# A change to a kernel

A Trainium2 kernel in Tile. Each change is traced through the code before it is run; then its result is given, and at the end why.

## The inputs

From the reference program:

~~~python
D_MODEL = 1024
BATCH = 1
SEQ = 512
DEPTH = 2
DEC_BATCH = 8
DEC_SEQ = 8
PAST_LEN = 4096
PAGE_SIZE = 128
N_AB = (DEPTH + 1) // 2
N_CONV = DEPTH // 2
A_HEADS = 8
A_HEAD_DIM = 64
A_WIDTH = A_HEADS * A_HEAD_DIM
DECAY_LORA = 64
AAA_LORA = 64
GATE_LORA = 128
A_PROJ = 3 * A_WIDTH + DECAY_LORA + AAA_LORA + GATE_LORA
A_SPLITS = (A_WIDTH, 2 * A_WIDTH, 3 * A_WIDTH, 3 * A_WIDTH + DECAY_LORA, 3 * A_WIDTH + DECAY_LORA + AAA_LORA)
A_GN_EPS = 64e-5
B_HEADS = 8
B_HEAD_DIM = 64
B_WIDTH = B_HEADS * B_HEAD_DIM
B_PROJ = 4 * B_WIDTH
RET_CHUNK = 128
ROPE_BASE = 10000.0
B_GN_EPS = 1e-5
CONV_W = 3
D_FF = 4 * D_MODEL
LN_EPS = 1e-5
ALPHA = (2.0 * DEPTH) ** 0.25
BETA = (8.0 * DEPTH) ** -0.25
kernel_name = 'hybrid_rwkv7_retnet_shortconv_step'
_first_inputs = setup_inputs
_narrow_inputs = setup_inputs
~~~

The reference program's inputs, by name, type and shape:

~~~text
x_prompt: float32 [1, 512, 1024]
x_sample: float32 [8, 8, 1024]
state_shift: float32 [1, 8, 1792]
state_wkv: float32 [1, 8, 8, 64, 64]
state_ret: float32 [1, 8, 8, 64, 64]
state_conv: float32 [1, 8, 2, 1024]
w_in_ab: float32 [1, 1024, 3840]
mu_a: float32 [1, 1792]
w0: float32 [1, 512]
w2: float32 [1, 64, 512]
a0: float32 [1, 512]
a2: float32 [1, 64, 512]
g2: float32 [1, 128, 512]
k_k: float32 [1, 512]
k_a: float32 [1, 512]
r_k: float32 [1, 8, 64]
lnx_g: float32 [1, 512]
lnx_b: float32 [1, 512]
gn_g: float32 [1, 512]
gn_b: float32 [1, 512]
w_out_ab: float32 [1, 1024, 1024]
w_in_conv: float32 [1, 1024, 3072]
conv_w: float32 [1, 3, 1024]
w_out_conv: float32 [1, 1024, 1024]
ln1_g: float32 [2, 1024]
ln1_b: float32 [2, 1024]
ln2_g: float32 [2, 1024]
ln2_b: float32 [2, 1024]
w_up: float32 [2, 1024, 4096]
w_down: float32 [2, 4096, 1024]
~~~

## The kernel

This version passes the check below. Parts that the changes do not touch are left out, as marked.

~~~python
import copy
from contextlib import ExitStack
import numpy as np
import concourse.bacc as bacc
import concourse.bass as bass
import concourse.tile as tile
from concourse import mybir
from concourse.bass_utils import run_bass_kernel_spmd
F32 = mybir.dt.float32
F32R = mybir.dt.float32r
AF = mybir.ActivationFunctionType
ALU = mybir.AluOpType
PSUM = bass.MemoryType.PSUM
P = 128
NT = 576
# ... lines 16 to 19 left out
class Trunk:
# ... lines 21 to 59 left out
    def parts(self, hi, lo, src):
        n = src.shape[1]
        c = self.chunk if len(src.shape) == 3 and n > 4 else n
        for i in range(0, n, c):
            s = slice(i, i + c)
            a = self.nc.scalar.copy(hi[:, s], src[:, s])
            b = self.nc.vector.tensor_tensor(out=lo[:, s], in0=src[:, s], in1=hi[:, s].bitcast(F32), op=ALU.subtract)
# ... lines 67 to 72 left out
    def ensure_(self, u, half=False):
        nc = self.nc
        u = min(u, self.nu - 1)
        while self.done <= u:
            if self.done in self.pairs:
# ... lines 78 to 81 left out
                for _ in self.half: pass
# ... lines 83 to 127 left out
    def mm(self, acc, u, k, x, g, first, last):
        s = slice(g * GN, (g + 1) * GN)
# ... lines 130 to 135 left out
    def gemm(self, u0, n, x, evac, head=0, tail=0, after=None, early=False, far=0):
# ... lines 137 to 142 left out
        for i, (js, g) in enumerate(slots):
# ... lines 144 to 152 left out
            accs = [self.p_acc.tile([P, GN], F32, tag="acc", name="acc") for _ in js]
# ... lines 154 to 161 left out
    def gemm7(self, u, x7, evac):
        for _ in self.steps7(u, x7, evac): pass
    def steps7(self, u, x7, evac, begun=False):
# ... lines 165 to 169 left out
        l, r = slice(0, GN), slice(GN, NT)
# ... lines 171 to 177 left out
        V, G = nc.vector, nc.gpsimd
        nc.scalar.copy(s1, product(0))
# ... lines 180 to 184 left out
        nc.scalar.copy(s5, product(3))
        add(V, u3, product(4), ta[:, r])
        add(G, ta[:, r], ta[:, r], s5)
        add(V, ta[:, r], product(5), ta[:, r])
        evac(0, ta)
        add(G, tb[:, r], u3, s5)
# ... lines 191 to 202 left out
    def ln_add(self, st, m, g, r, a, first):
        nc, cf = self.nc, self.cfg[st['n'], g]
        V, G = nc.vector, nc.gpsimd
        st[g, m] = r
        if m == 0:
# ... lines 208 to 214 left out
            nc.scalar.copy(c, ps)
            for x in range(KT):
                t = st['x'][x][:, g * GN:(g + 1) * GN]
                e = G if x in cf['pg'] else V
# ... lines 219 to 224 left out
        self.ln_sum(st, 's', m, g, r, cf['ds'], cf['sv'])
        t = self.p_tmp.tile([P, GN], F32, tag="t", name="lt", bufs=self.tb)
# ... lines 227 to 247 left out
    def ln_finish(self, st, g, par, out, last=False):
# ... lines 249 to 252 left out
        nc.scalar.copy(mn, mean)
# ... lines 254 to 301 left out
def consts():
# ... lines 303 to 308 left out
    d['ident'] = np.eye(128)
# ... lines 310 to 334 left out
    d['cd'] = np.exp(lg[hp] * 128.0)
    d['cds'] = np.exp(lg[hp] * 8.0)
    n1 = ('ident', 'id64', 'ob', 'ob2', 'st_p', 'in_p', 'st_s', 'in_s', 'ob16', 'cu', 'cus', 'bm')
# ... lines 338 to 340 left out
    for names in (n1, n2, [k for k in d if k not in n1 + n2]):
        o, cols = {}, 0
        for k in names:
            o[k] = (cols, d[k].shape[1])
            cols += d[k].shape[1]
# ... lines 346 to 357 left out
SCB = 4
# ... lines 359 to 362 left out
def beside(*gens):
    t, now = [[0.0, i, g] for i, g in enumerate(gens)], 0.0
# ... lines 365 to 373 left out
class Mixers:
# ... lines 375 to 377 left out
        self.bufs = {'hd': 2, 'e': 4, 'kr': 2, 'w6': 1}
# ... lines 379 to 381 left out
    def ld_consts(self):
# ... lines 383 to 385 left out
        self.C = {k: t[:, o:o + w] for k, (o, w) in self.coff[0].items()}
        po, pn = par_off()
        self.par = {k: self.T.par[:, o:o + w] for k, (o, w) in po.items()}
        lw = self.c.tile([P, 3, 512], F32, name='lw')
        nc.gpsimd.dma_start(lw, self.io['lw'])
        self.w2, self.a2, self.g2 = lw[:, 0], lw[:, 1], lw[:, 2]
        self.sho = self.c.tile([P, 14, 9], F32, name='sho')
        nc.gpsimd.dma_start(self.sho[:, :, 1:9], self.io['sh0'])
        self.ha0 = self.c.tile([P, 4], F32, name='ha0')
        self.omm = self.c.tile([P, 14], F32, name='omm')
        self.hka = self.c.tile([P, 4], F32, name='hka')
        self.omka = self.c.tile([P, 4], F32, name='omka')
        V = nc.vector
        V.tensor_scalar(out=self.ha0, in0=self.par['a0'], scalar1=0.5, scalar2=None, op0=ALU.mult)
        V.tensor_scalar(out=self.omm, in0=self.par['mu'], scalar1=-1.0, scalar2=1.0, op0=ALU.mult, op1=ALU.add)
        V.tensor_scalar(out=self.hka, in0=self.par['ka'], scalar1=0.5, scalar2=None, op0=ALU.mult)
        V.tensor_scalar(out=self.omka, in0=self.par['ka'], scalar1=-0.5, scalar2=1.0, op0=ALU.mult, op1=ALU.add)
    def ld_consts2(self):
        nc = self.nc
        cs = [self.e('kr'), self.e('kr')]
        for t, (o, w) in zip(cs, self.coff[1].values()):
            nc.scalar.dma_start(t, self.io['cst2'][:, o:o + w])
        t = self.m.tile([P, 9, 3, 64], F32, tag='b3', name='cst3', bufs=1).rearrange('p a b c -> p (a b c)')
        nc.scalar.dma_start(t[:, 0:self.io['cst3'].shape[1]], self.io['cst3'])
        self.C.update(cos=cs[0], sin=cs[1])
        self.C.update({k: t[:, o:o + w] for k, (o, w) in self.coff[2].items()})
    def new_set(self, pool, i):
        self.ls = pool.tile([P, 9, 3, 64], F32, name=f'la{i}')
        self.la, self.sv = self.ls[:, :, 0:2], self.ls[:, :, 2]
        self.lr = pool.tile([P, 2, 9, 2, 64], F32, name=f'lr{i}')
        self.uv = pool.tile([P, 2, 9, 64], F32, name=f'uv{i}')
        self.y8 = pool.tile([P, 64], F32, name=f'ye{i}')
        self.la8 = pool.tile([P, 2, 64], F32, name=f'lae{i}')
        self.sv8 = pool.tile([P, 2, 64], F32, name=f'sve{i}')
        self.os = pool.tile([P, 64], F32, name=f'os{i}')
    def act(self, *a, **k):
        self.tabled.append(self.nc.scalar.activation(*a, **k))
    def mxt(self):
        return self.mx.tile([P, 512], F32, tag='mx', name='mx')
# ... lines 425 to 435 stand in the diff
        accs = []
        for g in range(2):
            acc = self.acc2.tile([P, GN], F32, tag='acc2', name='acc2')
            for k in range(KT):
                T.mm(acc, u, k, self.xs, g, k == 0, k == KT - 1)
            accs.append(acc)
            yield g, acc
        del T.split[u]
    def shift(self, u, m, dst):
        nc = self.nc
        mu, om = self.par['mu'][:, m:m + 1], self.omm[:, m:m + 1]
        for g, acc in self.proj(u):
            nc.scalar.activation(dst[:, GN * g:GN * (g + 1)], acc, AF.Copy, scale=om)
            if g == 0:
                last = self.m.tile([P, 1], F32, tag='last', name='last', bufs=2)
                nc.scalar.copy(last, acc[:, GN - 1:GN])
                nc.vector.scalar_tensor_tensor(out=dst[:, 1:GN], in0=acc[:, 0:GN - 1], scalar=mu, in1=dst[:, 1:GN], op0=ALU.mult, op1=ALU.add)
                continue
            nc.vector.scalar_tensor_tensor(out=dst[:, GN:GN + 1], in0=last, scalar=mu, in1=dst[:, GN:GN + 1], op0=ALU.mult, op1=ALU.add)
            nc.vector.scalar_tensor_tensor(out=dst[:, GN + 1:512], in0=acc[:, 0:511 - GN], scalar=mu, in1=dst[:, GN + 1:512], op0=ALU.mult, op1=ALU.add)
            a3 = acc[:, 512 - GN:576 - GN].rearrange('p (b t) -> p b t', b=8)
            d3 = dst[:, 512:576].rearrange('p (b t) -> p b t', b=8)
            nc.vector.scalar_tensor_tensor(out=d3[:, :, 1:8], in0=a3[:, :, 0:7], scalar=mu, in1=d3[:, :, 1:8], op0=ALU.mult, op1=ALU.add)
            nc.vector.scalar_tensor_tensor(out=d3[:, :, 0], in0=self.sho[:, m, 1:9], scalar=mu, in1=d3[:, :, 0], op0=ALU.mult, op1=ALU.add)
            nc.scalar.copy(self.sho[:, m], acc[:, 511 - GN::8])
    def lora(self, u):
        nc = self.nc
        self.lt, self.tw, self.gd = self.e('lt'), self.e('tw'), self.e('gd')
        self.shift(u, 12, self.lt)
        nc.gpsimd.memset(self.tw[64:128], 1.0)
        self.act(self.tw[0:64], self.lt[0:64], AF.Tanh)
# ... lines 467 to 470 left out
    def bmm(self, lhsT, rhs, w=NT):
        r = []
        for o in range(0, w, GN):
            n = min(GN, w - o)
            ps = self.mxt()[:, 0:n]
            self.nc.tensor.matmul(ps, lhsT=lhsT, rhs=rhs[:, o:o + n], start=True, stop=True)
            r.append((slice(o, o + n), ps))
        return r
    def rsqrt(self, v):
        V, n = self.nc.vector, v.shape[-1]
        y = self.m.tile([P, n], F32, tag='rsy', name='rsy', bufs=2)
        a = self.m.tile([P, n], F32, tag='rsa', name='rsa', bufs=2)
        V.tensor_scalar(out=y.bitcast(I32), in0=v.bitcast(I32), scalar1=-0.5, scalar2=float(0x5f3759df), op0=ALU.mult, op1=ALU.add)
# ... lines 484 to 505 left out
    def reloadA(self, p):
# ... lines 507 to 509 left out
        vt = self.m.tile([P, 64 + NT], F32, tag='v', name='v', bufs=2)
        self.nc.gpsimd.memset(vt[:, 0:64], 0.0)
        self.nc.sync.dma_start(vt[:, 64:], self.sp[f'vA{p}'])
        return k, r, vt
    def pre(self, p, k, r, vt):
        nc, par, C = self.nc, self.par, self.C
        V, A, G = nc.vector, nc.scalar, nc.gpsimd
        m = self.m
        pc = slice(p, p + 1)
        cols = slice(128 * p, 128 * (p + 1))
        v = vt[:, 64:]
        c9 = lambda t_: t_.rearrange('p (c t) -> p c t', c=9)
        b8 = lambda t_: t_.rearrange('p (b t) -> p b t', b=8)
        Pv = self.e()
        Pi = m.tile([P, 592], F32, tag='pi', name='pi', bufs=1)
        Pp, Ps = Pi[:, 0:520].rearrange('p (c t) -> p c t', t=65), Pi[:, 520:592].rearrange('p (b t) -> p b t', t=9)
        G.memset(Pp[:, :, 0], 1.0)
        G.memset(Ps[:, :, 0], 1.0)
        a = self.e()
        kn = self.e()
        def decay():
            z = self.mxt()
            for j in range(4):
                nc.tensor.matmul(z[:, 128 * j:128 * (j + 1)], lhsT=self.tw[:, 128 * j:128 * (j + 1)], rhs=self.w2[:, cols], start=True, stop=True)
            zs = self.mxt()[0:64, 0:128]
            nc.tensor.matmul(zs, lhsT=self.tw[:, 512:576], rhs=self.w2[:, cols], start=True, stop=True)
            s = self.e('w6', 640)
            self.act(s[:, 0:512], z, AF.Tanh, scale=0.5)
            self.act(s[0:64, 512:640], zs, AF.Tanh, scale=0.5)
            V.tensor_scalar(out=s[:, 0:512], in0=s[:, 0:512], scalar1=1.0, scalar2=None, op0=ALU.add)
            V.tensor_scalar(out=s[0:64, 512:640], in0=s[0:64, 512:640], scalar1=1.0, scalar2=None, op0=ALU.add)
            yield 4
            cm = self.mxt()
            for j in range(4):
                nc.tensor.matmul(cm[:, 128 * j:128 * (j + 1)], lhsT=s[:, 128 * j:128 * (j + 1)], rhs=C['cu'], start=True, stop=True)
            self.act(Pp[:, :, 1:65], cm.rearrange('p (c t) -> p c t', c=8), AF.Exp, scale=-0.5 * EC)
            self.act(Pv[:, 0:512], cm, AF.Exp, scale=0.5 * EC)
            yield 4
            cs = self.mxt()[:, 0:64]
            nc.tensor.matmul(cs, lhsT=s[0:64, 512:640], rhs=C['cus'][0:64], start=True, stop=True)
# ... lines 550 to 556 stand in the diff
            A.activation(kn, k, AF.Square, scale=par['kk'][:, pc])
            ss = m.tile([P, 10], F32, tag='ss', name='ss', bufs=2)
            G.memset(ss, 1.0)
            sp = self.mxt()
            for w in range(5):
                n = 128 if w < 4 else 64
                nc.tensor.matmul(sp[0:n, 2 * w:2 * w + 2], lhsT=kn[:, 128 * w:128 * w + n], rhs=C['ob2'], start=True, stop=True)
            V.tensor_scalar(out=ss[:, 0:8], in0=sp[:, 0:8], scalar1=1e-24, scalar2=None, op0=ALU.max)
            V.tensor_scalar(out=ss[0:64, 8:10], in0=sp[0:64, 8:10], scalar1=1e-24, scalar2=None, op0=ALU.max)
            yield 3
            self.rsqrt(ss)
            yield 3
            rb = self.e('rb', 640)
            G.tensor_copy(rb.rearrange('p (w t) -> p w t', t=64), ss[:, :, None].to_broadcast([P, 10, 64]))
            yield 2
            rp = self.mxt()
            for w in range(4):
                nc.tensor.transpose(rp[:, 128 * w:128 * (w + 1)], rb[:, 128 * w:128 * (w + 1)], C['ident'])
            rq = self.mxt()[:, 0:64]
            nc.tensor.transpose(rq, rb[0:64, 512:640], C['ident'][0:64, 0:64])
            V.scalar_tensor_tensor(out=kn[:, 0:512], in0=k[:, 0:512], scalar=par['kk'][:, pc], in1=rp, op0=ALU.mult, op1=ALU.mult)
            V.scalar_tensor_tensor(out=kn[:, 512:576], in0=k[:, 512:576], scalar=par['kk'][:, pc], in1=rq, op0=ALU.mult, op1=ALU.mult)
            yield 1
        yield from beside(knorm(), decay())
        yield 1, 'b3'
        yield 1, 'set' + str(p % 2)
        b3 = m.tile([P, 9, 3, 64], F32, tag='b3', name='b3', bufs=1)
        la = self.la
        hr = (slice(0, 64), slice(64, 128))
        V.scalar_tensor_tensor(out=la[:, 0:8, 0], in0=Pp[:, :, 0:64], scalar=-1.0, in1=c9(kn)[:, 0:8], op0=ALU.mult, op1=ALU.mult)
        V.scalar_tensor_tensor(out=b8(la[:, 8, 0]), in0=Ps[:, :, 0:8], scalar=-1.0, in1=b8(kn[:, 512:576]), op0=ALU.mult, op1=ALU.mult)
        V.scalar_tensor_tensor(out=kn, in0=a, scalar=1.0, in1=kn, op0=ALU.add, op1=ALU.mult)
        for h in range(2):
            q = hr[h]
            V.scalar_tensor_tensor(out=b3[q, :, 2 * h], in0=c9(kn)[q], scalar=0.5, in1=c9(Pv)[q], op0=ALU.mult, op1=ALU.mult)
        yield 3
        A.activation(a, a, AF.Identity, scale=self.hka[:, pc], bias=self.omka[:, pc])
        G.tensor_tensor(out=k, in0=k, in1=a, op=ALU.mult)
        V.tensor_tensor(out=b3[:, :, 1], in0=c9(k), in1=c9(Pv), op=ALU.mult)
        V.tensor_tensor(out=la[:, 0:8, 1], in0=c9(r)[:, 0:8], in1=Pp[:, :, 1:65], op=ALU.mult)
        V.tensor_tensor(out=b8(la[:, 8, 1]), in0=b8(r[:, 512:576]), in1=Ps[:, :, 1:9], op=ALU.mult)
        yield 3
        pcl = m.tile([P, 16], F32, tag='pcl', name='pcl', bufs=2)
        G.tensor_copy(pcl[:, 0:8], Pp[:, :, 64])
        G.tensor_copy(pcl[:, 8:16], Ps[:, :, 8])
        V.scalar_tensor_tensor(out=k, in0=r, scalar=par['rk'][:, pc], in1=k, op0=ALU.mult, op1=ALU.mult)
        return la, b3, pcl
    def bonus(self, p, k, v):
        y = self.y[p] = self.e(f'y{p % 2}')
        for sl, ps in self.bmm(self.C['ob'], k):
            self.nc.vector.tensor_tensor(out=y[:, sl], in0=ps, in1=v[:, sl], op=ALU.mult)
        yield 3
    def stage(self, p, la, b3, pcl, vt):
        nc, C = self.nc, self.C
        V, A, G = nc.vector, nc.scalar, nc.gpsimd
        m = self.m
        hr = (slice(0, 64), slice(64, 128))
        lp = m.tile([P, 2, 9, 64], F32, tag='lp', name='lp', bufs=2)
        lr, sv, uv = self.lr, self.sv, self.uv
        for cc, st, inn in ((range(0, 4), 'st_p', 'in_p'), (range(4, 8), 'st_p', 'in_p'), (range(8, 9), 'st_s', 'in_s')):
# ... lines 617 to 627 stand in the diff
        for h in range(2):
            q = hr[h]
            G.tensor_tensor(out=b3[q, 0:8, h:h + 2], in0=b3[q, 0:8, h:h + 2],
                            in1=pcl[q, 0:8, None, None].to_broadcast([64, 8, 2, 64]), op=ALU.mult)
            b8 = b3[q, 8, h:h + 2].rearrange('p s (c t) -> p s c t', c=8)
            G.tensor_tensor(out=b8, in0=b8, in1=pcl[q, None, 8:16, None].to_broadcast([64, 2, 8, 8]), op=ALU.mult)
        d1 = self.dr.tile([8, 9, 16, 16], F32, tag='d1', name='d1', bufs=4)
        d2 = self.dr.tile([2, 8, 9, 16, 16], F32, tag='d2', name='d2', bufs=4)
        S = nc.sync
        for hb in range(8):
# ... lines 638 to 652 stand in the diff
            n = 4 if w0 < 7 else 2
            ps = self.mxt().rearrange('p (i t) -> p i t', i=4)
            for i in range(n):
                w = w0 + i
                k = 128 if w < 8 else 64
                nc.tensor.transpose(ps[0:k, i], vt[:, 64 + 64 * w:64 + 64 * w + k], C['ident'])
            lo = max(w0, 0)
            A.copy(uv[0:64, 1, lo:w0 + n], ps[0:64, lo - w0:n, 64:128])
            n0 = min(n, 8 - w0)
            A.copy(uv[64:128, 0, w0 + 1:w0 + 1 + n0], ps[64:128, 0:n0, 0:64])
        for h in range(2):
            o = hr[1 - h]
            G.tensor_copy(self.la8[o, h], lp[o, h, 8])
            G.tensor_copy(self.sv8[o, h], uv[o, h, 8])
        self.done.append(p)
        yield SD[5]
        ps = self.mxt().rearrange('p (c t) -> p c t', c=8)
        for c in range(8):
            for q in hr:
                self.tr(ps[q, c], la[q, c, 0], q)
        px = self.mxt().rearrange('p (c t) -> p c t', c=8)
        for c in range(8):
            for h in range(2):
                o = hr[1 - h]
                nc.tensor.matmul(px[hr[h], c], lhsT=lp[o, h, c], rhs=uv[o, h, c], start=True, stop=True)
        A.copy(la[:, 0:8, 0], ps)
        V.tensor_copy(sv[:, 0:8], px)
        yield 2
        return lp, lr, sv, uv, d1, d2
    def inverse(self, p, lp, d1, d2):
        nc, C = self.nc, self.C
        V, A, G = nc.vector, nc.scalar, nc.gpsimd
        m = self.m
        S = nc.sync
        hr = (slice(0, 64), slice(64, 128))
# ... lines 688 to 691 left out
        X = m.tile([P, 512], F32, tag='tt', name='X', bufs=1)[0:72, 0:256]
        S.dma_start(LX, d1.rearrange('b c s t -> (b c) (s t)'))
# ... lines 694 to 696 left out
        G.tensor_copy(XT.rearrange('p (j t) -> p j t', j=16), X.rearrange('p (t j) -> p j t', j=16))
        for i, (x, t0) in enumerate(((X, self.T0), (XT, self.Y0))):
            S.dma_start(d2[i].rearrange('b c s t -> (b c) (s t)'), x)
            for hb in range(8):
                h, b = divmod(hb, 4)
                S.dma_start(t0[16 * hb:16 * hb + 16, :, h, 16 * b:16 * b + 16], d2[i, hb, 0:8 + i].rearrange('c s t -> s c t'))
        lm = m.tile([P, 512], F32, tag='tt', name='lm', bufs=1).rearrange('p (c t) -> p c t', c=8)
        for h, q in enumerate(hr):
            G.tensor_tensor(out=lm[q], in0=lp[q, h, 0:8], in1=C['ob16'][q, None, :].to_broadcast([64, 8, 64]), op=ALU.mult)
            A.copy(self.lro[q], self.lr[q, h, 0:8])
        yield VT[3]
        bd = lambda x, c: x[:, c].rearrange('p h t -> p (h t)')
        ps = self.mxt().rearrange('p (i t) -> p i t', i=8)
        for c in range(8):
            nc.tensor.matmul(ps[:, c], lhsT=bd(self.T0, c), rhs=lm[:, c], start=True, stop=True)
        for h, q in enumerate(hr):
            A.copy(self.mb[q, :, h], ps[q])
        for h, q in enumerate(hr):
            G.tensor_copy(self.y8[q], self.Y0[q, 8, h])
# ... lines 716 to 718 left out
        for n in range(4):
            for j in range(0, 8, 4):
                ps = self.mxt().rearrange('p (i x t) -> p i x t', i=4, x=2)
                for i in range(4):
                    nc.tensor.matmul(ps[:, i], lhsT=bd(self.mb if n < 3 else self.Y0, j + i), rhs=v[:, j + i], start=True, stop=True)
                cs = slice(j, j + 4)
                if n < 3:
                    V.tensor_tensor(out=self.vv[:, cs], in0=ps, in1=rhs[:, cs], op=ALU.add)
                else:
                    for h, q in enumerate(hr):
                        A.copy(self.mb[q, cs, h], ps[q, :, 0])
                        V.tensor_copy(self.uv[q, h, cs], ps[q, :, 1])
# ... lines 731 to 733 left out
        V, nb = self.nc.vector, 16
# ... lines 735 to 750 left out
    def scan(self, p, pcl, lp):
        nc, C = self.nc, self.C
        V, A, G = nc.vector, nc.scalar, nc.gpsimd
        la, lr, sv, uv = self.la, self.lr, self.sv, self.uv
        hr = (slice(0, 64), slice(64, 128))
        S, m = self.wkvo[:, p], self.m
        f8 = lambda: self.mxt().rearrange('p (c t) -> p c t', c=8)
        G.tensor_tensor(out=la[:, 0:8, 0], in0=C['id64'][:, None, :].to_broadcast([P, 8, 64]), in1=pcl[:, 0:8, None].to_broadcast([P, 8, 64]), op=ALU.mult)
        for j in range(0, 8, 4):
            ps = self.mxt().rearrange('p (c x t) -> p c x t', c=4, x=2)
            for i in range(4):
                nc.tensor.matmul(ps[:, i], lhsT=self.mb[:, j + i].rearrange('p h t -> p (h t)'), rhs=self.lro[:, j + i], start=True, stop=True)
            d = la[:, j:j + 4]
            V.tensor_tensor(out=d, in0=ps, in1=d, op=ALU.add)
        yield -1, 'inv'
        yield SD[1]
        ps = f8()
        for c in range(8):
            for h in range(2):
                nc.tensor.matmul(ps[hr[h], c], lhsT=lr[:, h, c, 0], rhs=uv[:, h, c], start=True, stop=True)
        A.copy(sv[:, 1:8], ps[:, 0:7])
        A.copy(S, ps[:, 7])
        yield SD[2]
        yield 1, 'ch'
        ch = self.pc.tile([P, 512], F32, tag='ch', name='ch', bufs=1).rearrange('p (c t) -> p c t', c=8)
        for c in range(1, 8):
            for q in hr:
                nc.tensor.matmul(ch[q, c], lhsT=la[q, c, 0], rhs=sv[q, c], start=True, stop=True)
            d = sv[:, c + 1] if c < 7 else S
            V.tensor_tensor(out=d, in0=ch[:, c], in1=d, op=ALU.add)
            yield SD[3]
        yield -1, 'ch'
        yield 1, 'po'
# ... lines 784 to 792 stand in the diff
        nc, C = self.nc, self.C
        V, A, G = nc.vector, nc.scalar, nc.gpsimd
        la, lr, uv, ot = self.la, self.lr, self.uv, self.os
        la8, sv8 = self.la8, self.sv8
        m = self.m
        hr = (slice(0, 64), slice(64, 128))
        yield 1, 's0'
        s0 = m.tile([P, 8, 64], F32, tag='s0', name='s0', bufs=1)
        nc.gpsimd.dma_start(s0, self.io['wkv0'][:, p])
        yield 3
        u0 = self.mxt()[:, 0:128].rearrange('p (b x t) -> p b x t', b=8, x=2)
        for b in range(8):
            for h in range(2):
                q = hr[h]
                nc.tensor.matmul(u0[q, b], lhsT=s0[q, b], rhs=la[q, 8, :, 8 * b:8 * b + 8], start=True, stop=True)
        A.copy(ot.rearrange('p (b t) -> p b t', b=8), u0[:, :, 1])
        for h in range(2):
            q = hr[h]
            A.copy(la8[q, h].rearrange('p (b t) -> p b t', b=8), u0[q, :, 0])
            G.tensor_copy(sv8[q, h], C['id64'][q])
        yield 4
        X = self.mxt()[:, 0:64]
        for h in range(2):
            nc.tensor.matmul(X[hr[h]], lhsT=la8[:, h], rhs=sv8[:, h], start=True, stop=True)
        xs = m.tile([P, 64], F32, tag='rot', name='x8', bufs=2)
        A.copy(xs, X)
        U = self.mxt()[:, 0:64]
        for h in range(2):
            nc.tensor.matmul(U[hr[h]], lhsT=self.y8[hr[h]], rhs=xs[hr[h]], start=True, stop=True)
        A.copy(uv[hr[0], 0, 8], U[hr[0]])
        V.tensor_copy(uv[hr[1], 1, 8], U[hr[1]])
        yield 4
        O = self.mxt()[:, 0:64]
        for h in range(2):
            nc.tensor.matmul(O[hr[h]], lhsT=uv[:, h, 8], rhs=lr[:, h, 8, 1], start=True, stop=True)
        V.tensor_tensor(out=ot, in0=O, in1=ot, op=ALU.add)
# ... lines 829 to 839 stand in the diff
        nc.sync.dma_start(self.outs['swkv'][:, p], s0)
        yield -1, 's0'
        yield 4
    def hnorm(self, po, oT, eps, gam, bet, lock):
        nc, C = self.nc, self.C
        V, A, G = nc.vector, nc.scalar, nc.gpsimd
        m = self.m
        dt = self.e('hd', 640)
        d = dt.rearrange('p (w h t) -> p w h t', w=5, h=2)
        d3 = dt.rearrange('p (w t) -> p w t', w=10)
        sm = m.tile([P, 10], F32, tag='hs', name='hs', bufs=3)
        pb = self.mxt()[0:64, 0:128].rearrange('p (h t) -> p h t', h=2)
        nc.tensor.transpose(pb.rearrange('p h t -> p (h t)'), oT, C['ident'])
        G.memset(sm, 0.0)
        G.memset(d[64:128, 4], 0.0)
        p8 = po.rearrange('p w h t -> p (w h) t')
        V.tensor_reduce(out=sm[:, 0:8], in_=p8, axis=AX.X, op=ALU.add)
        V.tensor_reduce(out=sm[0:64, 8:10], in_=pb, axis=AX.X, op=ALU.add)
        V.tensor_scalar(out=sm, in0=sm, scalar1=1.0 / 64, scalar2=None, op0=ALU.mult)
        V.tensor_tensor(out=d3[:, 0:8], in0=p8, in1=sm[:, 0:8, None].to_broadcast([P, 8, 64]), op=ALU.subtract)
        V.tensor_tensor(out=d[0:64, 4], in0=pb, in1=sm[0:64, 8:10, None].to_broadcast([64, 2, 64]), op=ALU.subtract)
        yield HD[0]
        A.activation(p8, d3[:, 0:8], AF.Square)
        A.activation(pb, d[0:64, 4], AF.Square)
        vr = m.tile([P, 10], F32, tag='hs', name='hv', bufs=3)
        G.memset(vr, 0.0)
        V.tensor_reduce(out=vr[:, 0:8], in_=p8, axis=AX.X, op=ALU.add)
        V.tensor_reduce(out=vr[0:64, 8:10], in_=pb, axis=AX.X, op=ALU.add)
        V.tensor_scalar(out=vr, in0=vr, scalar1=1.0 / 64, scalar2=eps, op0=ALU.mult, op1=ALU.add)
        for l in lock: yield -1, l
        yield HD[1]
        self.rsqrt(vr)
        yield HD[2]
        V.tensor_tensor(out=d3, in0=d3, in1=vr[:, :, None].to_broadcast([P, 10, 64]), op=ALU.mult)
        yield 1
        ps = self.mxt()
        for w in range(4):
            nc.tensor.transpose(ps[:, 128 * w:128 * (w + 1)], d[:, w].rearrange('p h t -> p (h t)'), C['ident'])
        pb = self.mxt()[:, 0:64]
        nc.tensor.transpose(pb, d[0:64, 4].rearrange('p h t -> p (h t)'), C['ident'][0:64, 0:64])
# ... lines 880 to 882 left out
    def ya(self, p, po):
        nc, par, C = self.nc, self.par, self.C
        V, A, G = nc.vector, nc.scalar, nc.gpsimd
        m = self.m
        pc = slice(p, p + 1)
        hr = (slice(0, 64), slice(64, 128))
# ... lines 889 to 891 left out
        pb = self.mxt()[:, 0:64]
        for q in hr:
            self.tr(pb[q], self.os[q], q)
        V.tensor_reduce(out=sm[:, 0:8], in_=po, axis=AX.X, op=ALU.add)
        V.tensor_reduce(out=sm[:, 8:9], in_=pb, axis=AX.X, op=ALU.add)
        V.tensor_scalar(out=sm, in0=sm, scalar1=1.0 / 64, scalar2=None, op0=ALU.mult)
        V.tensor_tensor(out=d[:, 0:8], in0=po, in1=sm[:, 0:8, None].to_broadcast([P, 8, 64]), op=ALU.subtract)
        V.tensor_scalar(out=d[:, 8], in0=pb, scalar1=sm[:, 8:9], scalar2=None, op0=ALU.subtract)
        yield HD[0]
        A.activation(po, d[:, 0:8], AF.Square)
        A.activation(pb, d[:, 8], AF.Square)
        vr = m.tile([P, 10], F32, tag='hs', name='hv', bufs=3)[:, 0:9]
        V.tensor_reduce(out=vr[:, 0:8], in_=po, axis=AX.X, op=ALU.add)
        V.tensor_reduce(out=vr[:, 8:9], in_=pb, axis=AX.X, op=ALU.add)
        V.tensor_scalar(out=vr, in0=vr, scalar1=1.0 / 64, scalar2=A_EPS, op0=ALU.mult, op1=ALU.add)
        yield -1, 'po'
# ... lines 908 to 911 left out
        V.tensor_tensor(out=d, in0=d, in1=vr[:, :, None].to_broadcast([P, 9, 64]), op=ALU.mult)
        yield 1
        ps = self.mxt()
        for c in range(8):
            for q in hr:
                self.tr(ps[q, 64 * c:64 * c + 64], d[q, c], q)
        pb = self.mxt()[:, 0:64]
        for q in hr:
# ... lines 920 to 924 left out
        V.tensor_tensor(out=y, in0=dt, in1=y, op=ALU.add)
        for sl, ps in self.bmm(self.g2[:, 128 * p:128 * (p + 1)], self.gd):
            V.tensor_tensor(out=y[:, sl], in0=ps, in1=y[:, sl], op=ALU.mult)
# ... lines 928 to 930 left out
    def spill(self, u, name):
        t = self.e('stg')
        for g, acc in self.proj(u):
            self.nc.scalar.copy(t[:, GN * g:GN * (g + 1)], acc)
# ... lines 935 to 937 left out
    def ret_front(self, p):
        nc, C = self.nc, self.C
        V, A, G = nc.vector, nc.scalar, nc.gpsimd
# ... lines 941 to 945 left out
        vt = self.m.tile([P, 640], F32, tag='v', name='rvt', bufs=2)
        kt = self.e(('rb', 'w6')[p % 2], 640)
        if p < 2: self.y[4 + p] = self.e(('lt', 'tw')[p])
        g = self.y[4 + p]
        nc.sync.dma_start(g, self.sp[f'g{p}'])
        for nm, t in (('q', vt), ('k', kt)):
# ... lines 952 to 954 left out
        for x, t in zip(xs, (vt, kt)):
            V.tensor_tensor(out=t[:, 0:NT], in0=t[:, 0:NT], in1=C['sin'], op=ALU.mult)
            G.tensor_tensor(out=x, in0=x, in1=C['cos'], op=ALU.mult)
            V.tensor_tensor(out=x, in0=x, in1=t[:, 0:NT], op=ALU.add)
            yield 2
        self.act(vt[:, 0:NT], g, AF.Tanh, scale=0.5)
        v = kt[:, 0:NT]
        nc.sync.dma_start(v, self.sp[f'v{p}'])
        V.scalar_tensor_tensor(out=g, in0=vt[:, 0:NT], scalar=1.0, in1=g, op0=ALU.add, op1=ALU.mult)
        vt = vt.rearrange('p (c t) -> p c t', c=5)
        for x, nm in zip(xs, ('qd', 'kd')):
            c = C[nm][:, 128 * p:128 * (p + 1)]
            x4 = x[:, 0:512].rearrange('p (c t) -> p c t', c=4)
            G.tensor_tensor(out=x4, in0=x4, in1=c[:, None, :].to_broadcast([P, 4, 128]), op=ALU.mult)
            x8 = x[:, 512:576].rearrange('p (c t) -> p c t', c=8)
            G.tensor_tensor(out=x8, in0=x8, in1=c[:, None, 0:8].to_broadcast([P, 8, 8]), op=ALU.mult)
        yield 3
        kt = kt.rearrange('p (c t) -> p c t', c=5)
        lg = log_gamma()
        for src, dst, kd in ((v, vt, 0), (xs[1], kt, 1)):
            ps = self.mxt().rearrange('p (c t) -> p c t', c=4)
            for c in range(4):
                nc.tensor.transpose(ps[:, c], src[:, 128 * c:128 * (c + 1)], C['ident'])
            pq = self.mxt()[0:64, 0:128]
            nc.tensor.transpose(pq, src[:, 512:576], C['ident'])
            if kd:
                for h in range(2):
                    g = lg[2 * p + h]
                    A.activation(dst[:, 0:4, 64 * h:64 * h + 64], ps[:, :, 64 * h:64 * h + 64], AF.Copy, scale=float(np.exp(128 * g)))
                    A.activation(dst[0:64, 4, 64 * h:64 * h + 64], pq[:, 64 * h:64 * h + 64], AF.Copy, scale=float(np.exp(8 * g)))
            else:
                A.copy(dst[:, 0:4], ps)
                A.copy(dst[0:64, 4], pq)
            yield 2
        return xs + [vt, kt]
    def ret_back(self, p, q, k, vt, kt):
        nc, C, par = self.nc, self.C, self.par
# ... lines 992 to 1007 stand in the diff
            yield 2
        lk = ('ch', 'po')[p % 2]
        yield 1, lk
# ... lines 1011 to 1032 stand in the diff
                ps = self.mxt()[0:64, 0:64]
                nc.tensor.matmul(ps, lhsT=k[hr[h], 512:576], rhs=q[hr[h], 512:576], start=True, stop=True)
# ... lines 1035 to 1042 stand in the diff
            for h in range(2):
                nc.tensor.matmul(ps[hr[h]], lhsT=vt[0:64, 4, 64 * h:64 * h + 64], rhs=ss[:, h], start=True, stop=True)
            V.tensor_tensor(out=ot, in0=ot, in1=ps, op=ALU.add)
            yield 3
# ... lines 1047 to 1057 stand in the diff
        yield from beside(scan(), sample(), state())
        dn = yield from self.hnorm(po, ot, B_EPS, par['gng'][:, p:p + 1], par['gnb'][:, p:p + 1], (lk,))
        y = self.y[4 + p]
        V.scalar_tensor_tensor(out=y, in0=y, scalar=0.5, in1=dn, op0=ALU.mult, op1=ALU.mult)
        self.done.append(f'ret{p}')
def set_na(a, b):
    global SEQ, PROJ
    B = [('B', p, j) for p in range(4) for j in range(4)]
    s = lambda p: [('S', p, j) for j in range(3)]
    SEQ = [('A', 0, j) for j in range(3)] + s(1) + B[:a] + s(2) + B[a:a + b] + s(3) + B[a + b:]
    PROJ = [{'B': (14, 18, 22, 26)}.get(k, (4, 0, 8, 0))[j] + p for k, p, j in SEQ]
set_na(4, 1)
def wtile(w):
    K, M = w.shape
    return w.reshape(K // 1024, 8, 128, M // 128, 128).transpose(0, 3, 2, 1, 4).reshape(-1, 128, 1024)
def col(v):
    return v.reshape(-1, 128).T
def prep(inp):
    c = np.ascontiguousarray
    X = np.concatenate([inp['x_prompt'].reshape(512, 1024), inp['x_sample'].reshape(64, 1024)])
    d = {}
    d['x'] = X.T.reshape(8, 128, 576).transpose(1, 0, 2)
    t = wtile(inp['w_in_ab'][0])
    order = [12, 13]
    order += PROJ
    ws = [t[order], wtile(inp['w_out_ab'][0])]
    def mlp(l):
        up = wtile(inp['w_up'][l]); dn = wtile(inp['w_down'][l]).reshape(4, 8, 128, 1024)
        for q in range(4): ws.extend([up[8*q:8*q+8], dn[q]])
    mlp(0)
    t = wtile(inp['w_in_conv'][0])
# ... lines 1089 to 1097 left out
    lw[1, 64:] = inp['a2'][0]
# ... lines 1099 to 1152 left out
def drive(tc, *gens):
# ... lines 1154 to 1157 left out
    tc.cur_priority = base + max(p for _, p in SCHEDULE) + 10000
CFG = {(n, g): dict(ds=() if n else tuple(range(8)), dq=() if n else tuple(range(8)), sv=(7,), qv=(7,), pg=(1, 2, 3, 4, 5, 6, 7), mulv=(0, 3, 6), affv=()) for n in range(4) for g in range(2)}
# ... lines 1160 to 1168 left out
class Wout:
# ... lines 1170 to 1173 left out
    def weights(self, m, k0, n, keep=False):
# ... lines 1175 to 1177 left out
        self.nc.scalar.copy(hi, t)
# ... lines 1179 to 1182 left out
    def part(self, ks, first):
        nc, T = self.nc, self.T
        h = {}
        for i, k in enumerate(ks):
# ... lines 1187 to 1191 left out
            nc.scalar.copy(h[k][0], y)
            nc.gpsimd.tensor_tensor(out=h[k][1], in0=y, in1=h[k][0].bitcast(F32), op=ALU.subtract)
            yield 1
        for m in range(8):
            accs = [self.acc.tile([P, GN], F32, tag='wa', name='wa') for _ in range(2)]
            for j in range(0, len(ks), 2):
                n = min(2, len(ks) - j)
                hi, lo = self.weights(m, ks[j], n)
                for g, a in enumerate(accs):
                    for x in range(n):
                        T.mm3(a, hi[:, P * x:P * (x + 1)], lo[:, P * x:P * (x + 1)], *[c[:, GN * g:GN * (g + 1)] for c in h[ks[j + x]]], j + x == 0, j + x == len(ks) - 1)
            for g, a in enumerate(accs):
# ... lines 1204 to 1211 left out
def build(tc, i, o, coff):
    nc = tc.nc
    T = Trunk(tc, i['w'], ahead=2)
    with ExitStack() as es:
# ... lines 1216 to 1223 left out
        with ExitStack() as s1:
            M = Mixers(T, i, o, coff)
# ... lines 1226 to 1252 left out
            M1 = copy.copy(M)
            M1.new_set(sets, 1)
            T.ensure(0)
            for k in range(KT):
                t = (M, M1)[k // 4].lr.rearrange('p a b c d -> p (a b c d)')[:, NT * (k % 4):NT * (k % 4 + 1)]
                (nc.gpsimd if k % 2 else nc.scalar).dma_start(t, i['x'][:, k])
                nc.scalar.copy(M.xs[k][0], t)
# ... lines 1260 to 1262 left out
            MB = copy.copy(M)
            for n in ('ls', 'la', 'lr', 'sv', 'uv', 'y8', 'la8', 'sv8', 'os'):
                setattr(MB, n, getattr(M1, n))
            R = copy.copy(M)
            R.reto = R.m.tile([P, 4, 64], F32, name='reto', bufs=1)
            B0, B1 = copy.copy(M), copy.copy(MB)
            B0.mx = B1.mx = mxb
            se = ExitStack()
            def projs():
                for n, (kind, p, j) in enumerate(SEQ):
                    if kind == 'A':
                        M.proj_A(p, j, 2 + n)
                    elif kind == 'S':
# ... lines 1276 to 1291 left out
            def pres():
                for p in range(4):
                    X = (M, MB)[p % 2]
                    yield lambda: p < 2 or p - 2 in M.done
                    if p < 1:
                        yield lambda: len(M.ready) > p
                        k, r, vt = M.ready[p]
                    else:
                        yield lambda: f'A2{p}' in M.sp
                        k, r, vt = M.reloadA(p)
                    pr[p] = (yield from X.pre(p, k, r, vt)) + (vt,)
                    if p > 1: yield lambda: f'ya{p - 2}' in M.done
                    yield from X.bonus(p, k, vt[:, 64:])
                    M.done.append(f'bonus{p}')
            def stages():
                for p in range(4):
                    yield lambda: p in pr
                    la, b3, pcl, vt = pr[p]
                    st[p] = (pcl, (yield from (M, MB)[p % 2].stage(p, la, b3, pcl, vt)))
            pr = {}
            def back(p):
                X = (B0, B1)[p % 2]
                yield lambda: p in st
                pcl, (lp, lr, sv, uv, d1, d2) = st[p]
                yield from X.inverse(p, lp, d1, d2)
                M.done.append(f'inv{p}')
                po = yield from X.scan(p, pcl, lp)
                yield lambda: f'sam{p}' in M.done
                yield lambda: f'bonus{p}' in M.done
                yield from X.ya(p, po)
# ... lines 1322 to 1336 left out
            def wout():
                for n, (ks, ns) in enumerate(WP):
# ... lines 1339 to 1346 left out
            RF = copy.copy(R)
# ... lines 1348 to 1350 left out
            nc.sync.dma_start(o['pret'], R.reto)
            ss.close()
            se.close()
        with ExitStack() as s2:
# ... lines 1355 to 1375 left out
            nc.scalar.copy(T.hs[7][0], W.y[7])
# ... lines 1377 to 1383 left out
def trunk(T, es, par, i, o, w7, opened):
# ... lines 1385 to 1387 left out
    po, _ = par_off()
    const = es.enter_context(tc.tile_pool(name='cc', bufs=1))
    sc = const.tile([P, 8, 8, 2], F32, name='sc'); nc.gpsimd.dma_start(sc, i['sconv'])
    so = const.tile([P, 8, 9, 2], F32, name='so')
    cw = par[:, po['cw'][0]:po['cw'][0] + 24].rearrange('p (j m) -> p j m', j=3)
    gs = [slice(0, GN), slice(GN, NT)]
    b3 = lambda a: a.rearrange('p (b t) -> p b t', b=8)
    tmp = lambda n: pt.tile([P, GN], F32, tag='t', name=n, bufs=T.tb)
    cut = lambda pair, s: (pair[0][:, s], pair[1][:, s])
    def lnpar(n):
        b = par[:, po['ln'][0] + 16 * n:po['ln'][0] + 16 * n + 16]
        return b[:, 0:8], b[:, 8:16]
    def split(dst, src):
        T.parts(*dst, src)
# ... lines 1402 to 1406 left out
    def sums():
        for k in range(4):
            ts = [T.wide('ts').rearrange('p (a b) -> p a b', a=2) for _ in range(2)]
            t = lambda n: ts[n // 2][:, n % 2]
            (el, er), (ol, or_) = [[x[2 * k + j][:, s] for s in gs] for j in range(2)]
            for n, (a, b) in enumerate(((er, el), (or_, t(0)), (or_, er), (ol, t(1)))):
# ... lines 1413 to 1455 left out
    for g in range(2):
        for m, (hi, lo) in enumerate(w7):
# ... lines 1458 to 1473 left out
    def padded(k):
        u = T.wide('ue', 594)
        nc.gpsimd.memset(u[:, 0:2], 0.0)
        nc.gpsimd.tensor_copy(b3(u[:, 514:594])[:, :, 0:2], sc[:, k])
        return u
    def keep(u, k):
        nc.gpsimd.tensor_copy(so[:, k, 0], u[:, 512:514])
        nc.gpsimd.tensor_copy(so[:, k, 1:9], b3(u[:, 514:594])[:, :, 8:10])
    mul = lambda e, o, p, q: e.tensor_tensor(out=o, in0=p, in1=q, op=ALU.mult)
    def evac_in(j, g, a):
        i_, w = divmod(j, 3)
        V = nc.vector
        if w == 0:
            t = tmp('cg'); nc.scalar.copy(t, a); cgt[g] = t
        elif w == 1:
# ... lines 1489 to 1491 left out
            else:
                u = ue[i_]
                mul(V, u[:, 290:514], a[:, 0:224], cgt[1][:, 0:224])
                mul(V, b3(u[:, 514:594])[:, :, 2:10], b3(a[:, 224:288]), b3(cgt[1][:, 224:288]))
# ... lines 1496 to 1500 left out
        else:
# ... lines 1502 to 1505 left out
            else:
                mul(V, t[:, 0:224], a[:, 0:224], c[:, 288:512])
                mul(V, b3(t[:, 224:288]), b3(a[:, 224:288]), b3(c[:, 512:592])[:, :, 2:10])
            split(cut(hs[i_], gs[g]), t)
    def evac_in7(k0, w):
        def f(j, t):
# ... lines 1512 to 1515 left out
            elif w == 1:
                u = padded(k)
                mul(nc.gpsimd, u[:, 2:514], t[:, 0:512], cgt[j][:, 0:512])
                mul(nc.gpsimd, b3(u[:, 514:594])[:, :, 2:10], b3(t[:, 512:576]), b3(cgt[j][:, 512:576]))
# ... lines 1520 to 1522 left out
            else:
                c = cv[j]
                mul(V, t[:, 0:512], t[:, 0:512], c[:, 0:512])
                mul(V, b3(t[:, 512:576]), b3(t[:, 512:576]), b3(c[:, 512:592])[:, :, 2:10])
# ... lines 1527 to 1544 left out
~~~

## The check

Each version is built for the chip and then run in the instruction-level simulator with its race detector on. The run must end, and the outputs must be finite and agree with the reference within bounds. A version can fail by a data race, a semaphore race, a deadlock, NaN or inf, wrong values, a read of memory that it has not written, or a refusal by the build. The simulator fills memory that was never written with NaN and refuses most reads of bytes that still belong to an earlier tile. Tile gives a tile its slot at its first write; tiles of one tag take their slots in the order in which the code first writes them, while other ready work may be reordered; a deadlock over slots is found when the kernel is built.

## Change 1, to the kernel above

~~~diff
--- before.py
+++ after.py
@@ -425,11 +425,7 @@
     def e(self, tag='e', w=NT):
         return self.m.tile([P, w], F32, tag=tag, name=tag, bufs=self.bufs.get(tag, 1))
     def tr(self, out, src, q):
-        i = self.C['ident'][q, q]
-        if q.start:
-            self.nc.tensor.matmul(out, lhsT=src, rhs=i, start=True, stop=True)
-        else:
-            self.nc.tensor.transpose(out, src, i)
+        self.nc.tensor.matmul(out, lhsT=src, rhs=self.C['ident'][q, q], start=True, stop=True)
     def proj(self, u):
         T = self.T
         T.ensure(min(u + T.ahead, 29))
@@ -550,7 +546,7 @@
             self.act(Ps[:, :, 1:9], cs.rearrange('p (b t) -> p b t', b=8), AF.Exp, scale=-0.5 * EC)
             self.act(Pv[:, 512:576], cs, AF.Exp, scale=0.5 * EC)
             yield 2
-            for sl, ps in self.bmm(self.a2[64:128, cols], self.lt[64:128]):
+            for sl, ps in self.bmm(self.a2[:, cols], self.lt):
                 self.act(a[:, sl], ps, AF.Tanh, scale=0.5, bias=self.ha0[:, pc])
             yield 2
         def knorm():
@@ -617,11 +613,11 @@
             n = len(cc)
             cs = slice(cc[0], cc[0] + n)
             bc = lambda mk: mk[:, None, :].to_broadcast([P, n, 64])
-            for h in range(2):
-                q, o = hr[h], hr[1 - h]
-                ps = self.mxt()[:, 0:128 * n].rearrange('p (i x t) -> p i x t', i=n, x=2)
-                for i, c in enumerate(cc):
-                    nc.tensor.matmul(ps[:, i], lhsT=b3[q, c, h:h + 2].rearrange('p s t -> p (s t)'), rhs=la[q, c], start=True, stop=True)
+            both = [self.mxt()[:, 0:128 * n].rearrange('p (i x t) -> p i x t', i=n, x=2) for _ in range(2)]
+            for i, c in enumerate(cc):
+                for h, q in enumerate(hr):
+                    nc.tensor.matmul(both[h][:, i], lhsT=b3[q, c, h:h + 2].rearrange('p s t -> p (s t)'), rhs=la[q, c], start=True, stop=True)
+            for h, ps in enumerate(both):
                 V.tensor_tensor(out=lp[:, h, cs], in0=ps[:, :, 0], in1=bc(C[st]), op=ALU.mult)
                 V.tensor_tensor(out=lr[:, h, cs, 1], in0=ps[:, :, 1], in1=bc(C[inn]), op=ALU.mult)
             yield VT[0]
@@ -638,15 +634,15 @@
             b = hb % 4
             S.dma_start(d1[hb].rearrange('c s t -> s c t'), lp[16 * hb:16 * hb + 16, hb // 4, :, 16 * b:16 * b + 16])
         yield 1
-        for h in range(2):
-            q = hr[h]
-            ps = self.mxt().rearrange('p (i t) -> p i t', i=8)
-            for c in range(8):
-                nc.tensor.transpose(ps[:, c], b3[q, c, h:h + 2].rearrange('p s t -> p (s t)'), C['ident'][q, q])
-            A.copy(lr[:, h, 0:8, 0], ps)
-            ps = self.mxt()[:, 0:64]
-            nc.tensor.transpose(ps, b3[q, 8, h:h + 2].rearrange('p s t -> p (s t)'), C['ident'][q, q])
-            A.copy(lr[:, h, 8, 0], ps)
+        both = [self.mxt().rearrange('p (i t) -> p i t', i=8) for _ in range(2)]
+        for c in range(8):
+            for h, q in enumerate(hr):
+                nc.tensor.transpose(both[h][:, c], b3[q, c, h:h + 2].rearrange('p s t -> p (s t)'), C['ident'][q, q])
+        for h in range(2): A.copy(lr[:, h, 0:8, 0], both[h])
+        both = [self.mxt()[:, 0:64] for _ in range(2)]
+        for h, q in enumerate(hr):
+            nc.tensor.transpose(both[h], b3[q, 8, h:h + 2].rearrange('p s t -> p (s t)'), C['ident'][q, q])
+        for h in range(2): A.copy(lr[:, h, 8, 0], both[h])
         yield -1, 'b3'
         yield 2
         for w0 in (-1, 3, 7):
@@ -784,9 +780,10 @@
         po = self.pc.tile([P, 512], F32, tag='po', name='po', bufs=1).rearrange('p (c t) -> p c t', c=8)
         for c in range(8):
             for h, q in enumerate(hr):
-                nc.tensor.matmul(po[q, c], lhsT=lr[:, h, c, 1], rhs=uv[:, h, c], start=True, stop=c == 0)
-                if c:
-                    nc.tensor.matmul(po[q, c], lhsT=la[q, c, 1], rhs=sv[q, c], start=False, stop=True)
+                nc.tensor.matmul(po[q, c], lhsT=lr[:, h, c, 1], rhs=uv[:, h, c], start=True, stop=True)
+        for c in range(1, 8):
+            for q in hr:
+                nc.tensor.matmul(po[q, c], lhsT=la[q, c, 1], rhs=sv[q, c], start=False, stop=True, skip_group_check=True)
         yield SD[4]
         return po
     def sample(self, p, pcl):
@@ -829,11 +826,12 @@
         self.done.append(f'sam{p}')
         yield 1
         sp = self.mxt().rearrange('p (b t) -> p b t', b=8)
-        for h in range(2):
-            km = m.tile([P, 512], F32, tag='sc', name='km', bufs=SCB).rearrange('p (c t) -> p c t', c=8)
+        kms = [m.tile([P, 512], F32, tag='sc', name='km', bufs=SCB).rearrange('p (c t) -> p c t', c=8) for _ in range(2)]
+        for h, km in enumerate(kms):
             G.tensor_tensor(out=km, in0=lr[:, h, 8, 0][:, None, :].to_broadcast([P, 8, 64]),
                             in1=C['bm'][:, :, None].to_broadcast([P, 8, 64]), op=ALU.mult)
-            for b in range(8):
+        for b in range(8):
+            for h, km in enumerate(kms):
                 nc.tensor.matmul(sp[hr[h], b], lhsT=km[:, b], rhs=uv[:, h, 8], start=True, stop=True)
         G.tensor_tensor(out=s0, in0=s0, in1=pcl[:, 8:16, None].to_broadcast([P, 8, 64]), op=ALU.mult)
         V.tensor_tensor(out=s0, in0=s0, in1=sp, op=ALU.add)
@@ -992,16 +990,18 @@
         V, A, G = nc.vector, nc.scalar, nc.gpsimd
         m = self.m
         hr = (slice(0, 64), slice(64, 128))
-        s0 = m.tile([P, 592], F32, tag='pi', name='rs0', bufs=1)[:, 0:512].rearrange('p (b t) -> p b t', b=8)
+        t = m.tile([P, 592], F32, tag='pi', name='rs0', bufs=1)
+        s0, S2 = t[:, 0:512].rearrange('p (b t) -> p b t', b=8), t[:, 512:576]
         nc.sync.dma_start(s0, self.io['ret0'][:, p])
         S = m.tile([P, 2, 64], F32, tag='rS', name='rS', bufs=2)
-        G.memset(S, 0.0)
+        S = [S[:, 0], S[:, 1], S2, self.reto[:, p]]
         scs = []
-        for h in range(2):
-            ps = self.mxt().rearrange('p (c t) -> p c t', c=4)
-            for c in range(4):
-                cs = slice(128 * c, 128 * (c + 1))
+        both = [self.mxt().rearrange('p (c t) -> p c t', c=4) for _ in range(2)]
+        for c in range(4):
+            cs = slice(128 * c, 128 * (c + 1))
+            for h, ps in enumerate(both):
                 nc.tensor.matmul(ps[:, c], lhsT=k[hr[h], cs], rhs=q[hr[h], cs], start=True, stop=True)
+        for ps in both:
             sc = m.tile([P, 512], F32, tag='sc', name='sc', bufs=SCB).rearrange('p (c t) -> p c t', c=4)
             V.tensor_tensor(out=sc, in0=ps, in1=C['cz'][:, None, :].to_broadcast([P, 4, 128]), op=ALU.mult)
             scs.append(sc)
@@ -1011,22 +1011,25 @@
         po = self.pc.tile([P, 512], F32, tag=lk, name='rpo', bufs=1).rearrange('p (c h t) -> p c h t', c=4, h=2)
         ot = m.tile([P, 64], F32, tag='rot', name='rot', bufs=2)
         def scan():
+            ps = self.mxt()[:, 0:256].rearrange('p (c t) -> p c t', c=4)
             for c in range(4):
-                cs = slice(128 * c, 128 * (c + 1))
-                if c:
-                    nc.tensor.matmul(po[:, c].rearrange('p h t -> p (h t)'), lhsT=q[:, cs], rhs=S.rearrange('p h t -> p (h t)'), start=True, stop=False)
                 for h in range(2):
-                    nc.tensor.matmul(po[:, c, h], lhsT=scs[h][:, c], rhs=vt[:, c, 64 * h:64 * h + 64], start=(c == 0), stop=(c == 0 or h == 1))
-                ps = self.mxt()[:, 0:64]
+                    nc.tensor.matmul(ps[hr[h], c], lhsT=kt[:, c, 64 * h:64 * h + 64], rhs=vt[:, c, 64 * h:64 * h + 64], start=True, stop=True)
+            for c in range(4):
+                if c == 0:
+                    A.copy(S[c], ps[:, c])
+                else:
+                    V.scalar_tensor_tensor(out=S[c], in0=S[c - 1], scalar=C['cd'][:, p:p + 1], in1=ps[:, c], op0=ALU.mult, op1=ALU.add)
+            yield 2
+            for c in range(4):
                 for h in range(2):
-                    nc.tensor.matmul(ps[hr[h]], lhsT=kt[:, c, 64 * h:64 * h + 64], rhs=vt[:, c, 64 * h:64 * h + 64], start=True, stop=True)
-                for h in range(2):
-                    q_, d = hr[h], (S[hr[h], h] if c < 3 else self.reto[hr[h], p])
-                    if c == 0:
-                        A.copy(d, ps[q_])
-                    else:
-                        V.scalar_tensor_tensor(out=d, in0=S[q_, h], scalar=C['cd'][q_, p:p + 1], in1=ps[q_], op0=ALU.mult, op1=ALU.add)
-                yield 2
+                    nc.tensor.matmul(po[:, c, h], lhsT=scs[h][:, c], rhs=vt[:, c, 64 * h:64 * h + 64], start=True, stop=True)
+            yield 2
+            for c in range(1, 4):
+                for h, q_ in enumerate(hr):
+                    nc.tensor.matmul(po[:, c, h], lhsT=q[q_, 128 * c:128 * (c + 1)], rhs=S[c - 1][q_], start=False, stop=True, skip_group_check=True)
+            yield 2
+            yield 2
         def sample():
             ss = m.tile([64, 2, 64], F32, tag='rss', name='rss', bufs=1)
             for h in range(2):
@@ -1035,8 +1038,8 @@
                 V.tensor_tensor(out=ss[:, h], in0=ps, in1=C['in_s'][0:64], op=ALU.mult)
             yield 1
             ps = self.mxt()[:, 0:64]
-            for h in range(2):
-                for b in range(8):
+            for b in range(8):
+                for h in range(2):
                     nc.tensor.matmul(ps[hr[h], 8 * b:8 * b + 8], lhsT=s0[hr[h], b], rhs=q[hr[h], 512 + 8 * b:520 + 8 * b], start=True, stop=True)
             A.copy(ot, ps)
             ps = self.mxt()[:, 0:64]
@@ -1047,11 +1050,12 @@
         def state():
             yield RS
             sp = self.mxt().rearrange('p (b t) -> p b t', b=8)
-            for h in range(2):
-                km = m.tile([P, 512], F32, tag='sc', name='rkm', bufs=SCB).rearrange('p (c t) -> p c t', c=8)
+            kms = [m.tile([P, 512], F32, tag='sc', name='rkm', bufs=SCB).rearrange('p (c t) -> p c t', c=8) for _ in range(2)]
+            for h, km in enumerate(kms):
                 G.tensor_tensor(out=km[0:64], in0=kt[0:64, 4, None, 64 * h:64 * h + 64].to_broadcast([64, 8, 64]),
                                 in1=C['bm'][0:64, :, None].to_broadcast([64, 8, 64]), op=ALU.mult)
-                for b in range(8):
+            for b in range(8):
+                for h, km in enumerate(kms):
                     nc.tensor.matmul(sp[hr[h], b], lhsT=km[0:64, b], rhs=vt[0:64, 4, 64 * h:64 * h + 64], start=True, stop=True)
             V.scalar_tensor_tensor(out=s0, in0=s0, scalar=C['cds'][:, p:p + 1], in1=sp, op0=ALU.mult, op1=ALU.add)
             nc.sync.dma_start(self.outs['sret'][:, p], s0)
~~~

### Trace

1. The hunks, in the diff's order.
- `tr`: the transpose for `q.start == 0` becomes a matmul with `ident[q, q]`; the outputs are `mx` PSUM tiles.
- `decay`: `bmm` contracts over all 128 partitions of `a2` and `lt` instead of 64:128.
- `stage`, first hunk: two `mx` tiles are taken before their readers, and the matmuls alternate heads.
- `stage`, second hunk: the same for the transposes into `lr[:, h, :, 0]`.
- `scan`: all 16 `start=True` matmuls into `po` come first, then 14 `start=False` ones with `skip_group_check=True`.
- `sample`: two `sc` tiles are written before the matmuls into `sp`.
- `ret_back`, head: the memset is dropped, `S` becomes four [P, 64] views (two of `rS`, columns 512:576 of the `pi` tile, `reto[:, p]`), and two `mx` tiles are held together.
- `ret_back.scan`: the states come first, then 8 `start=True` and 6 `start=False` matmuls into `po`.
- `ret_back.sample`: the loop order is swapped.
- `ret_back.state`: two `sc` tiles are held together.

2. `tr`. The call is `matmul(out, lhsT=src, rhs=ident[q, q])` with q = 0:64, which gives `src.T @ I`, [64, 64], fp32, SBUF operands on partitions 0-63, output in PSUM partitions 0-63. Every caller passes the same q for `out` and `src`. Could the calls for q = 0:64 and q = 64:128 collide in one bank? They are different row tiles, but one writes quadrants 0-1 and the other quadrants 2-3. The Trainium skill's "PSUM — Partial Sum Buffer" ties the measured collision to one bank and one quadrant. Values are unchanged.

3. `a2` over 128 partitions. `lt[0:64]` is written by `shift(u, 12, self.lt)` over all partitions, so it is finite. `lw` is loaded whole by `dma_start(lw, self.io['lw'])`. The extra term is `lw[1, 0:64].T @ lt[0:64]`, which vanishes only if those rows are zero. The printed line is `lw[1, 64:] = inp['a2'][0]`; the line that creates `lw` is left out. This point stays open, and at worst it changes finite values.

4. `stage` matmuls and transposes. For n = 4 each tile is 512 columns, one bank; for n = 1 it is 128 columns. Head 0 uses rows 0-63 and writes `both[0]`, head 1 uses rows 64-127 and writes `both[1]`; both outputs span 128 partitions. Alternating row tiles therefore land in two live tiles, which sit in different banks. Each matmul has `start=True, stop=True` on its own columns, and clearing bits leaves data, so all columns are valid when `V.tensor_tensor` and `A.copy` read them. Does holding two `mx` slots deadlock? `both[1]` is first written at i = 0, while `both[0]` is released only after its reader, which needs the matmul at i = 3. Kept in the written order, that needs two slots. The pool's `bufs` is left out. In `hnorm`, `pb` stays live across `yield HD[0]`, and `ret_front` takes `ps` and `pq` before copying, though the latter could run with one slot. The slot count is not settled by printed lines.

5. `scan`, RWKV. `po` is [P, 512] fp32, 2048 bytes per partition, one whole bank. Before the change each (c, h) with c > 0 was `start=True` directly followed by `start=False` on the same columns. Now the first loop runs c = 0..7, h = 0, 1. The same skill page states that a first matmul clears the written-bits of the whole 2 KiB bank on the quadrants it writes, and that a later matmul without the flag overwrites where the bit is clear; matmuls complete in program order.
- c = 0, h = 0: clears quadrants 0-1, sets columns 0:64.
- c = 1, h = 0: clears quadrants 0-1 again, sets columns 64:128 only.
- c = 4, h = 0: only columns 256:320 are set afterwards.
- c = 7, h = 0: only columns 448:512 are set. For h = 1 the same holds on quadrants 2-3.

Second loop: at c = 1, columns 64:128 have clear bits, so `la[q, 1, 1].T @ sv[q, 1]` replaces `lr.T @ uv` instead of adding. The same happens for c = 2..6. At c = 7 the bits are set and the sum is right; c = 0 has no second matmul and keeps its data. Can Tile interleave the loops back into pairs? All 30 matmuls write one tile in one bank, and the `start=False` ones also wait for the serial `sv` chain. Any `start=True` of a later chunk of the same head issued between a pair breaks it, and the code writes all of them first. Chunks 1 to 6, tokens 64 to 447, lose the in-chunk term on both heads of every p. The values are finite and wrong. `skip_group_check=True` is there to silence the group check's objection to `start=False` after `stop=True`; it changes no bit.

6. `sample` and `state`, tag `sc`, `SCB = 4`. In `ret_back`, `scs` holds two slots until the `po` matmuls of `scan`, and `kms` adds two, which makes 4. `scs` is released by matmuls that need no new `sc` tile. The RWKV `sample` can want two more, and first writes follow code order: each pair is written adjacently, with only an `mx` tile `sp` needed to finish. No cycle shows in printed lines, but the interleaving by `drive` and `beside` is left out. The alternating matmuls into `sp` share a row tile and write different quadrant pairs with `start=True, stop=True`.

7. `S` without the memset. `A.copy(S[0], ps[:, 0])` writes all 128 partitions; `S[1]`, `S2` and `reto[:, p]` are each written from the previous state before any read. `ps[hr[h], c]` is written for both heads and c = 0..3, columns 0:256. `S2` lies inside 592 columns and is disjoint from `s0` at 0:512. The update has one PSUM input, one SBUF input and a pointer scalar on partition 0 upward, legal for VectorE. The matmul reads `S[0..2][q_]` on the same rows as `q[q_, ...]`. No unwritten read arises.

8. `ret_back.scan`, `po`. Again one bank, with outputs on all 128 partitions. The eight `start=True` matmuls run (0,0) to (3,1), each clearing the whole bank on four quadrants; afterwards only columns 448:512 are set. In the last loop (1,0), (1,1), (2,0), (2,1) and (3,0) overwrite the `scs @ vt` term, and only (3,1) accumulates. That is a second certain source of wrong values.

9. The same loop has a further hazard. `lhsT=q[0:64, ...]` and `lhsT=q[64:128, ...]` are different row tiles, issued back to back, both writing partitions 0-127 of the bank of `po`. The skill page warns that two TensorE writes from different row tiles into one bank and quadrant collide, and Tile gives two TensorE instructions queue order only. On the chip this is a bank conflict. Whether the race detector models overlap of two matmuls in one queue, the Trainium skill does not say. In `ret_back.sample` the swapped loop alternates row tiles too, but into separate quadrant pairs, so it closes as in step 2.

10. Weighing. The lost accumulation of steps 5 and 8 occurs on every schedule, the simulator follows the written-bits, and it reaches the outputs as finite errors over most prompt tokens. The row-tile conflict of step 9 would stop the run earlier than the output comparison if it is reported, but that rests on unstated detector behaviour and on actual overlap. A slot deadlock on `mx` or `sc` depends on unseen lines. The forecast is a run that ends with wrong values, with a reported bank conflict as the next likeliest failure.

Verdict before the run: it gives wrong values (chance of passing: 6 in 100).

### Result

The version failed with a data race.

~~~text
PsumBankConflict: PSUM bank conflict (core 0): PE WRITE(rpo_4320) and the earlier PE WRITE(rpo_4320) both use PSUM bank 0, partitions 0-31, and nothing orders them: the earlier instruction is PE instruction #2436 and engine PE is only synchronized with PE instructions through #2414. PSUM collision: two Tensor Engine matmuls from different row tiles (stationary operands at SBUF partitions 0 and 64, tiling mode 64x128) write the same PSUM bank quadrant (partitions 0-127 and 0-127) without ordering. The PE array runs different row tiles of one tiling mode concurrently; on trn2 this is NRT error 1004 (PSUM_COLLISION) at 4 or more fp32 columns per matmul and silently wrong sums at 1-2 columns.
Prior Instruction I-4473 :  PE Matmult out=[dt.float32@rpo_4320_set+128:[[512, 128], [1, 64]]] in=[dt.float32@rS_4276_set:[[128, 64], [1, 64]], dt.float32@e_3926_set+128:[[576, 64], [1, 128]]] start_tensor_calc=False stop_tensor_calc=True tile_size=(64, 128) tile_position=(0, 0) 
Current Instruction I-4474 :  PE Matmult out=[dt.float32@rpo_4320_set+192:[[512, 128], [1, 64]]] in=[dt.float32@rS_4276_set+8192:[[128, 64], [1, 64]], dt.float32@e_3926_set+36992:[[576, 64], [1, 128]]] start_tensor_calc=False stop_tensor_calc=True tile_size=(64, 128) tile_position=(64, 0) 
~~~

## Trying a fix

Step 9 found this: I-4473 and I-4474 are (1,0) and (1,1), row tiles 0 and 64 into `rpo`. A repair must supply one K=128 row tile, with zeros across heads. Steps 5 and 8 hold too: each bank and quadrant needs only one `start=True`.

~~~diff
--- before.py
+++ after.py
@@ -781,5 +781,5 @@
         for c in range(8):
             for h, q in enumerate(hr):
-                nc.tensor.matmul(po[q, c], lhsT=lr[:, h, c, 1], rhs=uv[:, h, c], start=True, stop=True)
+                nc.tensor.matmul(po[q, c], lhsT=lr[:, h, c, 1], rhs=uv[:, h, c], start=c == 0, stop=True, skip_group_check=c > 0)
         for c in range(1, 8):
             for q in hr:
@@ -1021,12 +1021,15 @@
                 else:
                     V.scalar_tensor_tensor(out=S[c], in0=S[c - 1], scalar=C['cd'][:, p:p + 1], in1=ps[:, c], op0=ALU.mult, op1=ALU.add)
+            for h, q_ in enumerate(hr):
+                G.memset(kt[q_, 0:3, 64 - 64 * h:128 - 64 * h], 0.0)
+                for c in range(3):
+                    A.copy(kt[q_, c, 64 * h:64 * h + 64], S[c][q_])
             yield 2
             for c in range(4):
                 for h in range(2):
-                    nc.tensor.matmul(po[:, c, h], lhsT=scs[h][:, c], rhs=vt[:, c, 64 * h:64 * h + 64], start=True, stop=True)
+                    nc.tensor.matmul(po[:, c, h], lhsT=scs[h][:, c], rhs=vt[:, c, 64 * h:64 * h + 64], start=c + h == 0, stop=True, skip_group_check=c + h > 0)
             yield 2
             for c in range(1, 4):
-                for h, q_ in enumerate(hr):
-                    nc.tensor.matmul(po[:, c, h], lhsT=q[q_, 128 * c:128 * (c + 1)], rhs=S[c - 1][q_], start=False, stop=True, skip_group_check=True)
+                nc.tensor.matmul(po[:, c].rearrange('p h t -> p (h t)'), lhsT=q[:, 128 * c:128 * (c + 1)], rhs=kt[:, c - 1], start=False, stop=True, skip_group_check=True)
             yield 2
             yield 2
~~~

Chunks 0 to 2 of `kt` are dead after the state products, so they hold three block-diagonal states without more SBUF, and each inter-chunk product becomes one full-row matmul. One bit clear per bank and quadrant lets first products overwrite and second ones add. The risks are a PE reorder that puts a later product before the clearing one, nonzero rows of `a2` from step 3, and a conflict elsewhere that this one hid. A pass is likelier than not. Chance of passing: 80 in 100.

The patched version passed the check.

The check reported no unordered row-tile pair in this run; the patched version was not run on a chip. The try's "must" is too strong: giving each row tile its own PSUM tile would also keep the two writes out of one bank, with the two results added afterwards. The patch cures the fault: each `q` product into `po` uses all 128 rows. It gives up the per-head products straight from `S[c - 1]`, adding two memsets and six copies per `p`, which wait for the state products' reads of `kt`. The `start` edits were not tested alone, and step 3's zero rows rest on a left-out line.

## Why change 1 failed

Row tiles of one tiling mode run concurrently, so two that write one bank quadrant need ordering, disjoint columns or not. The message states this, and the Trainium skill's "PSUM — Partial Sum Buffer" gives error 1004 at 4 or more fp32 columns; these write 64, so a chip would be harmed too. Before the change, one matmul with `lhsT=q[:, cs]` over all 128 rows, against a block-diagonal `S` zeroed by `G.memset(S, 0.0)`, protected these lines.

The trace in hindsight. Step 9 found the exact pair, both row tiles "writing partitions 0-127 of the bank of `po`", and called it a bank conflict on the chip. Step 10 went wrong by ranking it second: "that rests on unstated detector behaviour and on actual overlap". The message objects that "nothing orders them" and names no timed overlap. The printed loop shows this: `for h, q_ in enumerate(hr)` issues rows 0:64 and 64:128 back to back into one tile, and both read `S[c - 1]`, finished by one instruction, so the second has no new wait. The check counts this as a data race, reported before outputs are compared. The counts in steps 5 and 8 hold on recount: 16 plus 14 and 8 plus 6 matmuls, with only columns 448:512 left set. The patched version mends that bit clearing too, but no run showed its wrong values alone.

To carry over. When a 128-row matmul is split into per-head matmuls on rows 0:64 and 64:128, check whether two from different rows, with nothing that orders them, write the same PSUM bank and quadrant, since disjoint columns do not separate them. Such an unordered pair is met during the run and ranks above wrong values, which show only at the final comparison.
